# A change to a kernel

A Trainium2 kernel in raw Bass. Each change is traced through the code before it is run; then its result is given, and at the end why.

## The inputs

From the reference program:

~~~python
D_MODEL = 1024
BATCH = 1
SEQ = 256
DEPTH = 2
CHUNK = 64
N_MIXERS = 2
D_FF = 256 * ((8 * D_MODEL // 3 + 255) // 256)
RMS_EPS = 1e-6
L2_EPS = 1e-6
SC_WIDTH = 3
GDN_HEAD_DIM = 128
GDN_K_HEADS = D_MODEL // 128
GDN_V_HEADS = 2 * GDN_K_HEADS
GDN_KEY_DIM = GDN_K_HEADS * GDN_HEAD_DIM
GDN_VAL_DIM = GDN_V_HEADS * GDN_HEAD_DIM
GDN_CONV_WIDTH = 4
GDN_CONV_DIM = 2 * GDN_KEY_DIM + GDN_VAL_DIM
GDN_IN_DIM = GDN_CONV_DIM + GDN_VAL_DIM + 2 * GDN_V_HEADS
N_SC_LAYERS = (DEPTH + 1) // 2
N_GDN_LAYERS = DEPTH // 2
N_NORMS = 6
DEPTH_2 = 1
NSA_HEADS = 8
NSA_KV_HEADS = 2
NSA_HEAD_DIM = 64
NSA_GROUP = NSA_HEADS // NSA_KV_HEADS
NSA_WIDTH = NSA_HEADS * NSA_HEAD_DIM
CMP_BLOCK = 32
CMP_STRIDE = 16
SLC_BLOCK = 64
SLC_TOPK = 16
WINDOW = 512
Q_BLOCK = 128
FORCE_SCORE = 1e4
NEG_INF = -1e30
RWKV_HEADS = 8
RWKV_HEAD_DIM = 64
RWKV_WIDTH = RWKV_HEADS * RWKV_HEAD_DIM
DECAY_RANK = 64
ICLR_RANK = 64
VRES_RANK = 32
GATE_RANK = 128
LNX_EPS = 1e-5 * RWKV_HEAD_DIM
EPS = 1e-6
def setup_inputs(seed=0):
    out = dict(first_inputs(seed))
    for name, value in second_inputs(seed + 1).items():
        if name != "x":
            out[name + "_2"] = value
    return out
def setup_inputs(seed=0):
    import zlib
    import numpy as np
    out = dict(_drawn_inputs(seed))
    spreads = {}
    factors = {'gdn_dt_bias': 53.976,
     'gdn_norm_w': 4.634,
     'qk_gain_2': 8.0,
     'cmp_pe_2': 7.28,
     'rwkv_w_up_2': 4.495,
     'rwkv_k_k_2': 34.162,
     'rwkv_k_a_2': 3.441,
     'rwkv_ln_w_2': 3.864,
     'rwkv_ln_b_2': 23.71,
     'gdn_a_log': 8.0}
    for name, (base, spread) in spreads.items():
        noise = np.random.default_rng([zlib.crc32(name.encode()), seed]).standard_normal(out[name].shape)
        drawn = base * np.exp(spread * noise) if base else spread * noise
        out[name] = __import__('jax').numpy.asarray(drawn.astype(out[name].dtype))
    for name, factor in factors.items():
        out[name] = (out[name] * factor).astype(out[name].dtype)
    return out
~~~

## The kernel

This version passes the check below. Parts that the changes do not touch are left out, as marked.

~~~python
from contextlib import ExitStack
import numpy as np
import concourse.bass as bass
from concourse import mybir
F32 = mybir.dt.float32
F32R = mybir.dt.float32r
ALU = mybir.AluOpType
ACT = mybir.ActivationFunctionType
AX = mybir.AxisListType
P = 128
SEQ = 256
TB = SEQ // P
D = 1024
DC = D // P
D_FF = 2816
FC = D_FF // P
EPS = 1e-6
HEAD = 128
KH, VH = 8, 16
CONV = 4096
ROWS = 2
RAWS, HIGHS = 10, 6
AHEAD = HIGHS - 1
GW = 512
# ... lines 25 to 49 left out
        at = off
# ... lines 51 to 74 left out
    for name, at, n in (("low", 1536, 256), ("k", 512, 512), ("r", 0, 512), ("v", 1024, 512)):
# ... lines 76 to 155 left out
def build(nc, ins, out, stages):
    groups = weight_groups(ins)
    groups = [g for g in groups if g[0].rsplit("_", 1)[0] in stages or g[0] in stages]
    tiles = []
    tiles_of = [[] for _ in groups]
# ... lines 161 to 165 left out
    half_first = {"sc_out": (0, 4, 8), "mix_out": (0, 4, 8), "gdn_out": (0, 8, 12, 16)}
    for gi, g in enumerate(groups):
# ... lines 168 to 179 left out
    first = {}
    for gi, g in enumerate(groups):
        first.setdefault(g[0], gi)
    width = [len(g[2]) * g[3] for g in groups]
    ctx = ExitStack()
    with ctx:
        def sb(name, shape, dt=F32):
            return ctx.enter_context(nc.sbuf_tensor(name, shape, dt))
        def at(name, shape, off, dt=F32):
            return nc.alloc_sbuf_tensor_at(name, shape, dt, offset=off)
        def sem(name):
            return ctx.enter_context(nc.semaphore(name))
        raw_at = (nc.sbuf_base + 31) // 32 * 32
# ... lines 193 to 200 stand in the diff
        hl = at("hl", [P, FC, SEQ], slab_at + FC * SEQ * 4, F32R)
        res = sb("res", [P, TB, D])
        work_at = nc.sbuf_base
        work = sb("work", [P, TB, D])
        gain_at = nc.sbuf_base
        gain = [sb(f"gain{i}", [P, D]) for i in range(2)]
        ident = sb("ident", [P, P])
# ... lines 208 to 216 left out
        gate_s = [[sb(f"gate_s{i}{t}", [P, 256]) for t in range(TB)] for i in range(2)]
        prod = [[sb(f"prod{i}{t}", [P, GW]) for t in range(TB)] for i in range(2)]
        ssq = sb("ssq", [P, TB, 2])
        msq = sb("msq", [P, TB])
        rstd = sb("rstd", [P, TB])
# ... lines 222 to 227 stand in the diff
        for b, part in enumerate(vec_rows):
            r = 0
            for name, _, n in part:
                col[name] = (b, r)
                r += n
        def vcol(name, i):
# ... lines 234 to 249 stand in the diff
        res_in = [[sem(f"res_in{t}{h}") for h in range(2)] for t in range(TB)]
        gain_in = [sem(f"gain_in{i}") for i in range(2)]
# ... lines 252 to 254 left out
        vec_tr = sem("vec_tr")
        vec_ready = sem("vec_ready")
        pre_sq = sem("pre_sq")
        pre_ms = sem("pre_ms")
        pre_rstd = sem("pre_rstd")
# ... lines 260 to 265 left out
        silu_ready = sem("silu_ready")
# ... lines 267 to 269 left out
        conv_half = sem("conv_half")
# ... lines 271 to 276 stand in the diff
        stage_rows = [arena[:, b * P:(b + 1) * P] for b in range(5)]
        class Carve:
            def __init__(self, start, size):
                self.at, self.end = start, start + size
            def __call__(self, name, shape, dt=F32):
                t = at(name, [P] + shape, self.at, dt)
                self.at += 4 * int(np.prod(shape))
                assert self.at <= self.end, name
# ... lines 285 to 311 stand in the diff
        def wait_used(eng, t):
            gi, k0, kn = tiles[t]
            if k0 + kn == groups[gi][4]:
                eng.wait_ge(acc_ready[1], gi + 1)
            else:
                eng.wait_ge(used, early[t + 1])
        def load(sp, t):
            gi, k0, kn = tiles[t]
            n = width[gi]
            _, w, cols, piece, _ = groups[gi]
            if t >= RAWS:
                wait_used(sp, t - RAWS)
# ... lines 324 to 337 left out
        def high_to(act, last):
            while split["high"] <= min(last, len(tiles) - 1):
                t = split["high"]
                gi, _, kn = tiles[t]
                n = kn * width[gi]
                act.wait_ge(landed[t % RAWS], 32 * (t // RAWS + 1))
                if t >= HIGHS:
                    wait_used(act, t - HIGHS)
                nc.scalar.activation(high[t % HIGHS][:, 0:n], raw[t % RAWS][:, 0:n], ACT.Copy).then_inc(high_ready, 1)
                split["high"] += 1
        def low_to(dve, last):
            while split["low"] <= min(last, len(tiles) - 1):
                t = split["low"]
                gi, _, kn = tiles[t]
                n = kn * width[gi]
                dve.wait_ge(high_ready, t + 1)
                nc.vector.tensor_tensor(low[t % RAWS][:, 0:n], raw[t % RAWS][:, 0:n],
                                high[t % HIGHS][:, 0:n].bitcast(F32), ALU.subtract).then_inc(low_ready, 1)
                split["low"] += 1
        def stream_act(act, gi):
            high_to(act, tiles_of[gi][-1] + AHEAD)
        def stream_dve(dve, gi):
            low_to(dve, tiles_of[gi][-1] + AHEAD)
        def tile_products(pe, t, tb, xa, xb, before=None):
            gi, k0, kn = tiles[t]
            n, k = width[gi], groups[gi][4]
            if tb == 0:
# ... lines 365 to 370 stand in the diff
                    before(k0 + kk, tb)
                wh = high[t % HIGHS][:, kk * n:(kk + 1) * n]
                wl = low[t % RAWS][:, kk * n:(kk + 1) * n]
                a, b = (x(k0 + kk, tb) if callable(x) else x[:, k0 + kk, tb * P:(tb + 1) * P] for x in (xa, xb))
# ... lines 375 to 377 left out
            if k0 + kn == k:
                mm.then_inc(acc_ready[tb], 1)
            elif tb == 1:
                mm.then_inc(used, 1)
        def products(pe, gi, xa, xb, before=None, at_=None, then=None, at2=None, then2=None):
            for i, t in enumerate(tiles_of[gi]):
                if then is not None and i == at_:
                    then()
                if then2 is not None and i == at2:
# ... lines 387 to 392 stand in the diff
            for tb in range(TB):
                for i, t in enumerate(ts):
# ... lines 395 to 403 left out
        def last_products(pe, gi, s, xa, xb, before=None, then={}, skip=0):
            body, tail = tail_of(gi)
            for i, t in enumerate(body):
                if i < skip:
                    continue
                if i in then:
                    then[i]()
                for tb in range(TB):
                    tile_products(pe, t, tb, xa, xb, before)
            for t in tail:
                tile_products(pe, t, 0, xa, xb, before)
            for i, t in enumerate(tail):
                if s is not None and i >= len(tail) - 2:
                    turn_x(pe, s, 0, i - len(tail) + 2)
                tile_products(pe, t, 1, xa, xb, before)
        def free_unit(pe, u):
            if u >= 2:
                pe.wait_ge(tr_free[u % 2], u // 2)
        def keep_clock(pe, count, bank=aux[1]):
# ... lines 423 to 434 left out
        def x_high(act, s, tb, hs=range(2)):
# ... lines 436 to 442 left out
        def x_low(dve, s, tb, hs=range(2)):
# ... lines 444 to 451 left out
        def wait_x(pe, s):
            def before(k, tb):
# ... lines 454 to 476 left out
        def branch_square(act, s, c, tb):
            act.wait_ge(acc_ready[tb], s.out + c + 1)
            nc.scalar.activation(prod[c][tb][:, :], at_acc(s.out + c, tb)[:, :], ACT.Square, scale=D ** -0.5 / s.factor,
                                 accum_out=ssq[:, tb, c:c + 1]).then_inc(post_sq[tb], 1)
        def branch_copy(act, s, c, tb):
            act.wait_ge(acc_ready[tb], s.out + c + 1)
            nc.scalar.activation(work[:, tb, c * GW:(c + 1) * GW], at_acc(s.out + c, tb)[:, :],
                                 ACT.Copy).then_inc(left(s.out + c, tb), 1)
        def branch_gain(dve, s, c, tb):
            dve.wait_ge(post_sq[tb], 2 * s.norm + c + 1)
            dve.wait_ge(gain_in[s.norm % 2], 16 * (s.norm // 2 + 1))
            nc.vector.tensor_tensor(work[:, tb, c * GW:(c + 1) * GW], at_acc(s.out + c, tb)[:, :],
                                    gain[s.norm % 2][:, c * GW:(c + 1) * GW], ALU.mult).then_inc(left(s.out + c, tb), 1)
# ... lines 490 to 496 stand in the diff
                branch_gain(dve, s, 1, tb)
                dve.wait_ge(post_rstd, TB * s.norm + tb + 1)
            for c in range(2):
                if s.last:
                    dve.wait_ge(acc_ready[tb], s.out + c + 1)
                    h = res[:, tb, c * GW:(c + 1) * GW]
                    nc.vector.tensor_tensor(h, h, at_acc(s.out + c, tb)[:, :], ALU.add).then_inc(res_ready, 1)
# ... lines 504 to 569 left out
        def silu(act, gi):
            for tb in range(TB):
                act.wait_ge(acc_ready[tb], gi + 1)
                nc.scalar.activation(gate_s[gi % 2][tb][:, :], at_acc(gi, tb)[:, 0:256], ACT.Silu,
                                     scale=prs[:, tb:tb + 1]).then_inc(silu_ready, 1)
        def gate_times_up(dve, gi, sil):
            for tb in range(TB):
                dve.wait_ge(silu_ready, sil + tb + 1)
                nc.vector.scalar_tensor_tensor(prod[gi % 2][tb][:, 0:256], at_acc(gi, tb)[:, 256:512], prs[:, tb:tb + 1],
                                               gate_s[gi % 2][tb][:, :], ALU.mult, ALU.mult).then_inc(left(gi, tb), 1)
        def transpose_prod(pe, gi, u):
            free_unit(pe, u)
            for tb in range(TB):
                wait_left(pe, gi, tb)
            for c in range(2):
                for tb in range(TB):
# ... lines 586 to 591 stand in the diff
            nc.scalar.activation(flat[:, g * 512:(g + 1) * 512], tr[u % 2][:, :], ACT.Copy).then_inc(hh_ready, 1)
        def hidden_low(dve, g, u, hhc):
            dve.wait_ge(hh_ready, hhc + g + 1)
            fh, fl = (x[:, :, :].rearrange("p c t -> p (c t)") for x in (hh, hl))
            s = slice(g * 512, (g + 1) * 512)
            nc.vector.tensor_tensor(fl[:, s], tr[u % 2][:, :], fh[:, s].bitcast(F32), ALU.subtract).then_inc(tr_free[u % 2], 1)
        FG = FC // 2
        class Ffn:
            factor, half_first = 0.5, False
            def __init__(self, name, g0, vector):
                self.name, self.g0, self.gain = name, g0, vector
                self.up, self.out = first[name + "_up"], first[name + "_down"]
                self.head = self.up
# ... lines 605 to 656 stand in the diff
                self.n, self.norm = plan["pre"], plan["post"]
                self.norm_unit = plan["unit"]
                self.unit = plan["unit"] + DC // 2
                plan["pre"] += 1
# ... lines 661 to 665 left out
            def sp(self, sp):
# ... lines 667 to 679 left out
            def pe(self, pe, nxt):
# ... lines 681 to 690 left out
                def before(k, tb):
# ... lines 692 to 695 left out
            def conv_act(self, act, g):
                u = self.unit + g
                act.wait_ge(tr_ready, u + 1)
                for c in range(2):
                    nc.scalar.activation(conv_fm[:, 2 * g + c, :], tr[u % 2][:, c * SEQ:(c + 1) * SEQ], ACT.Copy,
                                         scale=vcol("sc_conv", 2 * DC + 2 * g + c)).then_inc(conv0, 1)
# ... lines 702 to 783 left out
        class Inverse:
# ... lines 785 to 857 left out
            def start_dve(self, dve, r, h):
# ... lines 859 to 870 left out
                for q in range(2):
                    u = self.U(r)[:, p[0] + q:p[-1] + 1:2, 1:64:2]
# ... lines 873 to 879 stand in the diff
            LEAD = 1
            TAIL = ((6, 2), (7, 3), (8, 2), (9, 1))
            FIRST = 2
            VALUES = ({0: ("in", 8), 1: ("taps", 8), 2: ("silu", 8), 3: ("back", 8), 4: ("in", 9), 5: ("taps", 9), 6: ("silu", 9), 7: ("back", 9),
# ... lines 884 to 887 left out
            def __init__(self):
# ... lines 889 to 907 left out
                q0, k0, t0 = arena_at, arena_at + 8192, arena_at + 16384
# ... lines 909 to 942 left out
                self.s_eg = c("gdn_eg", [VH])
                self.s_etail = c("gdn_etail", [VH])
                self.s_nbe = c("gdn_nbe", [VH])
                self.s_qs, self.s_ks, self.s_kr2, self.s_kr = (c("gdn_" + x, [TB, KH]) for x in ("qs", "ks", "kr2", "kr"))
# ... lines 947 to 968 stand in the diff
                self.g_taps = sem("gdn_taps")
# ... lines 970 to 1007 left out
                self.g_oms = sem("gdn_oms")
# ... lines 1009 to 1015 stand in the diff
                self.g_last_t = sem("gdn_last_t")
# ... lines 1017 to 1022 left out
            def sp(self, sp):
                gain_sp(sp, self.norm, ins["norm_g"][1, 3, :])
            def small_sp(self, sp):
                if self.norm:
                    sp.wait_ge(res_ready, 4 * self.norm)
                sp.dma_start(self.s_alog[:, :], ins["gdn_a_log"][0].partition_broadcast(P)).then_inc(self.g_small_in, 16)
                sp.dma_start(self.s_dtb[:, :], ins["gdn_dt_bias"][0].partition_broadcast(P)).then_inc(self.g_small_in, 16)
            def channel_rows_pe(self, pe):
# ... lines 1031 to 1034 left out
                for tb in range(TB):
# ... lines 1036 to 1045 left out
                    mm.then_inc(acc_ready[tb], 1)
# ... lines 1047 to 1055 left out
            def gates_act(self, act):
                gi = self.ba
                for tb in range(TB):
# ... lines 1059 to 1102 stand in the diff
                    gi = self.qk_groups[s // 2]
                    free_unit(pe, u)
# ... lines 1105 to 1110 left out
                    mm.then_inc(tr_ready, 1)
# ... lines 1112 to 1135 left out
            def back_act(self, act, p):
                bank = self.back_bank(p)
# ... lines 1138 to 1144 left out
            def silu_act(self, act, s):
                act.wait_ge(tr_free[(self.unit + s) % 2], (self.unit + s) // 2 + 1)
                x = self.channels(s).rearrange("p c t -> p (c t)")
                nc.scalar.activation(x, x, ACT.Silu).then_inc(self.g_silu, 1)
# ... lines 1149 to 1159 left out
            def norms_dve(self, dve, p):
# ... lines 1161 to 1166 left out
                if p == 3:
                    nc.vector.tensor_scalar(self.s_qe[:, :, :].rearrange("p t (h v) -> p (t h) v", v=2),
                                            self.s_qs[:, :, :].rearrange("p t h -> p (t h)").unsqueeze(2).broadcast_to([P, TB * KH, 2]),
                                            EPS * HEAD, EPS * EPS * HEAD, ALU.mult, ALU.add).then_inc(self.g_qe_ready, 1)
                if p >= 4:
                    nc.vector.tensor_scalar(self.s_ks[:, :, heads], self.s_ks[:, :, heads], EPS, None, ALU.add).then_inc(self.g_ks_ready, 1)
# ... lines 1173 to 1179 stand in the diff
            def key_factors_dve(self, dve):
                dve.wait_ge(self.g_kr_ready, 1)
                nc.vector.tensor_tensor(self.s_br[:, :, :].rearrange("p t (a v) -> p t a v", v=2),
                                        self.s_beta[:, :, :].rearrange("p t (a v) -> p t a v", v=2),
                                        self.s_kr[:, :, :].unsqueeze(3).broadcast_to([P, TB, KH, 2]), ALU.mult).then_inc(self.g_br_ready, 1)
# ... lines 1185 to 1259 left out
            def pe(self, pe, nxt):
                first_products(pe, self)
                self.channel_rows_pe(pe)
                for g in range(1, 4):
# ... lines 1264 to 1270 stand in the diff
                        products(pe, self.qk_groups[g], xh, xl, at_=2, then=lambda: self.pairs_pe(pe, 2 * g - 2))
                    self.pairs_pe(pe, 2 * g - 1)
# ... lines 1273 to 1598 left out
            def spread_pool(self, pool, B):
# ... lines 1600 to 1606 stand in the diff
                    nc.gpsimd.tensor_scalar(self.gm[:, j, :], beyond[:, :], self.s_g[:, tb, h:h + 1], None, ALU.mult).then_inc(self.g_gm_ready, 1)
            def decay_pe(self, pe, B):
                pe.wait_ge(self.g_gm_ready, 8 * B + 8)
                if B == 0:
                    for u in (self.unit + 6, self.unit + 7):
                        pe.wait_ge(tr_free[u % 2], u // 2 + 1)
# ... lines 1613 to 1841 left out
        class Steps:
            def __init__(self, name, order):
                self.sem, self.order, self.n = sem(name), order, 0
                self.at = {x: i + 1 for i, x in enumerate(order)}
            def one(self, name):
                assert self.order[self.n] == name, (self.order[self.n], name)
                self.n += 1
                return 1
# ... lines 1850 to 2013 left out
                            act.wait_ge(self.DV.sem, self.DV.at["kn"])
# ... lines 2015 to 2235 left out
                                                       ALU.mult).then_inc(DV.sem, DV.one(("kn", b, tb) if (b, tb) != (1, 1) else "kn"))
# ... lines 2237 to 2318 left out
                pe.wait_ge(DV.sem, DV.at["kn"])
# ... lines 2320 to 2352 left out
                    pe.wait_ge(DV.sem, DV.at["P", u])
# ... lines 2354 to 2540 left out
                        nc.vector.tensor_scalar(o, o, self.coef[:, u % 2, i:i + 1], None, ALU.mult).then_inc(DV.sem, DV.one(("P", u, b, tb) if i < 3 else ("P", u)))
# ... lines 2542 to 2651 left out
                act.wait_ge(AC.sem, AC.at["kk", 3])
# ... lines 2653 to 3151 left out
            def silu_act(self, act, g):
                u = self.unit + 2 * g
                act.wait_ge(tr_free[u % 2], u // 2 + 1)
                a = self.conv[g % 2][0]
                nc.scalar.activation(a[:, :, :], a[:, :, :], ACT.Silu).then_inc(self.silu_done, 1)
# ... lines 3157 to 3163 left out
            def place(self, x, g):
                x = x[:, :, :].rearrange("p c t -> p (c t)")
                return x[:, g * 512:(g + 1) * 512]
            def high_act(self, act, g):
                act.wait_ge(self.y_done, g + 1)
                nc.scalar.activation(self.place(hh, g), self.y[g % 2][:, :], ACT.Copy).then_inc(self.high_done, 1)
# ... lines 3170 to 3229 left out
        for s_, nxt in follow:
            s_.last = nxt is None
        def rows_start(eng, b, sem_):
            r = 0
            for _, rows, n in vec_rows[b]:
                for c in range(P // rows.shape[1]):
                    eng.dma_start(stage_rows[b][r:r + n, c * rows.shape[1]:(c + 1) * rows.shape[1]], rows).then_inc(sem_, 16)
                r += n
        def x_start(eng, tb):
            for h in range(2):
# ... lines 3240 to 3259 stand in the diff
        for s_ in order:
            if isinstance(s_, (GatedDelta, Mixer)):
                small[tiles_of[s_.head + 3][0]].append(s_.small_sp)
        for s_, nxt in follow:
# ... lines 3264 to 3266 left out
        def _(sp):
# ... lines 3268 to 3284 left out
        def _(pool):
# ... lines 3286 to 3321 left out
        @block.scalar
# ... lines 3323 to 3329 stand in the diff
            x_high(act, order[0], 0, (1,))
            high_to(act, 4)
# ... lines 3332 to 3338 left out
        def _(dve):
            dve.wait_ge(vec_ready, 1)
# ... lines 3341 to 3351 left out
        def _(pe):
            pe.wait_ge(ident_ready, 1)
# ... lines 3354 to 3360 stand in the diff
            for s_, nxt in follow:
# ... lines 3362 to 3368 left out
def kernel(**inputs):
# ... lines 3370 to 3373 left out
    for name in _NAMES:
        a = np.ascontiguousarray(inputs[name])
        arrays[f"in_{name}"] = a
        ins[name] = nc.dram_tensor(f"in_{name}", a.shape, mybir.dt.from_np(a.dtype), kind="ExternalInput").ap()
# ... lines 3378 to 3381 left out
~~~

## The check

Each version is built for the chip and then run in the instruction-level simulator with its race detector on. The run must end, and the outputs must be finite and agree with the reference within bounds. A version can fail by a data race, a semaphore race, a deadlock, NaN or inf, wrong values, a read of memory that it has not written, or a refusal by the build. The simulator fills memory that was never written with NaN and refuses most reads of bytes that still belong to an earlier tile.

## Change 1, to the kernel above

~~~diff
--- before.py
+++ after.py
@@ -193,8 +193,8 @@
         raw = [sb(f"raw{i}", [P, ROWS * GW]) for i in range(RAWS)]
         low = [at(f"low{i}", [P, ROWS * GW], raw_at + i * ROWS * GW * 4, F32R) for i in range(RAWS)]
         high = [sb(f"high{i}", [P, ROWS * GW], F32R) for i in range(HIGHS)]
-        xh = sb("xh", [P, DC, SEQ], F32R)
-        xl = sb("xl", [P, DC, SEQ], F32R)
+        xhl = sb("xhl", [P, 2, DC, SEQ], F32R)
+        xh, xl = xhl[:, 0], xhl[:, 1]
         slab_at = nc.sbuf_base
         slab = sb("slab", [P, 2 * FC * SEQ])
         hh = at("hh", [P, FC, SEQ], slab_at, F32R)
@@ -222,6 +222,7 @@
         pss = sb("pss", [P, TB])
         pms = sb("pms", [P, TB])
         prs = sb("prs", [P, TB])
+        peps = sb("peps", [P, TB])
         vec_rows = column_rows(ins)
         vec = sb("vec", [P, 5 * P])
         col = {}
@@ -234,16 +235,16 @@
             b, r = col[name]
             at_ = b * P + r
             return vec[:, at_ + i:at_ + i + 1] if isinstance(i, int) else vec[:, bass.ds(i + at_, 1)]
-        acc = [[ctx.enter_context(nc.psum_tensor(f"acc{i}{t}", [P, GW], F32)) for t in range(TB)] for i in range(2)]
-        banks = acc[0] + acc[1]
-        tr = [ctx.enter_context(nc.psum_tensor(f"tr{i}", [P, GW], F32)) for i in range(2)]
-        aux = [ctx.enter_context(nc.psum_tensor(f"aux{i}", [P, GW], F32)) for i in range(2)]
+        pairs = [ctx.enter_context(nc.psum_tensor(n, [P, 2, GW], F32)) for n in ("acc0", "acc1", "tr", "aux")]
+        acc0, acc1, tr, aux = ([p[:, i, :] for i in range(2)] for p in pairs)
+        acc = [acc0, acc1]
+        banks = acc0 + acc1 + aux
         landed = [sem(f"landed{i}") for i in range(RAWS)]
         high_ready = sem("high_ready")
         low_ready = sem("low_ready")
         used = sem("used")
         acc_ready = [sem(f"acc_ready{t}") for t in range(TB)]
-        acc_free = [sem(f"acc_free{i}") for i in range(2 * TB)]
+        acc_free = [sem(f"acc_free{i}") for i in range(3 * TB)]
         tr_ready = sem("tr_ready")
         tr_free = [sem(f"tr_free{i}") for i in range(2)]
         rows_in = [sem("rows_in_first"), sem("rows_in_rest")]
@@ -271,6 +272,14 @@
         sc_hh = sem("sc_hh")
         sc_hl = sem("sc_hl")
         stored = sem("stored")
+        eps_ready = sem("eps_ready")
+        lo_ready = sem("lo_ready")
+        summed = sem("summed")
+        gate_scaled = sem("gate_scaled")
+        gate_silu = sem("gate_silu")
+        hidden_ready = sem("hidden_ready")
+        hidden_hh = sem("hidden_hh")
+        hidden_hl = sem("hidden_hl")
         arena_at = nc.sbuf_base
         arena = sb("arena", [P, 10 * 1024])
         lvfull = arena[:, 1024:1024 + 384].rearrange("p (l c) -> p l c", l=6)
@@ -285,27 +294,46 @@
                 return t
         conv_fm = arena[:, 0:DC * SEQ].rearrange("p (c t) -> p c t", c=DC)
         y_fm = [arena[:, (DC + 2 * i) * SEQ:(DC + 2 * i + 2) * SEQ] for i in range(2)]
-        place, earlier, count = [], [], [0] * 4
+        c = Carve(arena_at + 8 * 1024, 18 * 1024)
+        lows = [c(f"lows{i}", [4, SEQ]) for i in range(2)]
+        sums = [c(f"sums{i}", [4, SEQ]) for i in range(2)]
+        rb = c("rb", [SEQ])
+        place, earlier, count = [], [], [0] * 6
+        turned_nth, summed_before, turned_count, on_acc = {}, {}, 0, [0] * 4
         for gi, g in enumerate(groups):
-            if g[0] == "gdn_vz":
+            up = g[0] in ("ffn00_up", "ffn01_up", "ffn10_up", "ffn11_up")
+            if up and gi > first[g[0]]:
+                turned_nth[gi] = turned_count
+                turned_count += 1
+                place.append([])
+                if (gi - first[g[0]]) % 2:
+                    on_acc = [turned_count] * 4
+                earlier.append(list(count))
+                continue
+            if up:
+                place.append([4, 5])
+            elif g[0] == "gdn_vz":
                 place.append([0, 1])
             elif first.get("mix_low", len(groups)) <= gi <= first.get("mix_pn0", -1):
                 place.append([0, 1])
             elif g[0] == "gdn_out":
                 place.append([2 * (gi - first["gdn_out"]) + t for t in range(TB)])
             else:
-                low_pair = gi == 0 or 2 in place[-1] or 3 in place[-1]
+                low_pair = not place[-1] or 2 in place[-1] or 3 in place[-1]
                 place.append([0, 1] if low_pair else [2, 3])
             earlier.append([count[b] for b in place[gi]])
             for b in place[gi]:
                 count[b] += 1
+                if b < 4 and on_acc[b]:
+                    summed_before[gi] = on_acc[b]
+                    on_acc[b] = 0
         def at_acc(gi, tb):
             return banks[place[gi][tb]]
         def left(gi, tb):
             return acc_free[place[gi][tb]]
         def wait_left(eng, gi, tb):
             eng.wait_ge(left(gi, tb), earlier[gi][tb] + 1)
-        plan = dict(unit=0, pre=0, post=0, sil=0, hhc=0)
+        plan = dict(unit=0, pre=0, post=0, sil=0, hhc=0, ffn=0)
         early = [0]
         for gi, k0, kn in tiles:
             early.append(early[-1] + (k0 + kn < groups[gi][4]))
@@ -365,6 +393,8 @@
                 pe.wait_ge(low_ready, t + 1)
             if k0 == 0 and earlier[gi][tb]:
                 pe.wait_ge(left(gi, tb), earlier[gi][tb])
+            if k0 == 0 and tb == 0 and gi in summed_before:
+                pe.wait_ge(summed, 2 * summed_before[gi])
             o = at_acc(gi, tb)[:, 0:n]
             for kk in range(kn):
                 if before is not None:
@@ -387,6 +417,23 @@
                     then2()
                 for tb in range(TB):
                     tile_products(pe, t, tb, xa, xb, before)
+        def turned_products(pe, gi, two, then={}):
+            k = groups[gi][4]
+            for i, t in enumerate(tiles_of[gi]):
+                if i in then:
+                    then[i]()
+                _, k0, kn = tiles[t]
+                pe.wait_ge(low_ready, t + 1)
+                for c in range(4):
+                    o = two[c // 2][:, c % 2, :]
+                    for kk in range(kn):
+                        cols = slice(kk * GW + c * P, kk * GW + (c + 1) * P)
+                        nc.tensor.matmul(o, high[t % HIGHS][:, cols], xhl[:, :, k0 + kk, :], start=(k0 + kk == 0), stop=False)
+                        mm = nc.tensor.matmul(o[:, 0:SEQ], low[t % RAWS][:, cols], xh[:, k0 + kk, :], start=False, stop=(k0 + kk == k - 1))
+                    if k0 + kn == k and c % 2:
+                        mm.then_inc(acc_ready[c // 2], 1)
+                    elif c == 3:
+                        mm.then_inc(used, 1)
         def first_products(pe, s):
             before = wait_x(pe, s)
             ts = tiles_of[s.head]
@@ -490,7 +537,10 @@
         def branch_add(dve, s, tb):
             if s.norm is not None:
                 dve.wait_ge(post_sq[tb], 2 * s.norm + 2)
-                nc.vector.tensor_scalar(msq[:, tb:tb + 1], ssq[:, tb, 1:2], ssq[:, tb, 0:1], EPS / s.factor ** 2,
+                if s.unscaled is not None:
+                    dve.wait_ge(eps_ready, s.unscaled + 1)
+                nc.vector.tensor_scalar(msq[:, tb:tb + 1], ssq[:, tb, 1:2], ssq[:, tb, 0:1],
+                                        EPS / s.factor ** 2 if s.unscaled is None else peps[:, tb:tb + 1],
                                         ALU.add, ALU.add).then_inc(post_ms, 1)
                 if s.half_first:
                     branch_gain(dve, s, 0, tb)
@@ -586,6 +636,11 @@
                     mm = nc.tensor.transpose(tr[u % 2][:, c * SEQ + tb * P:c * SEQ + (tb + 1) * P],
                                              prod[gi % 2][tb][:, c * P:(c + 1) * P], ident[:, :])
             mm.then_inc(tr_ready, 1)
+        def gate_times_up_unscaled(dve, gi, sil):
+            for tb in range(TB):
+                dve.wait_ge(silu_ready, sil + tb + 1)
+                nc.vector.tensor_tensor(prod[gi % 2][tb][:, 0:256], at_acc(gi, tb)[:, 256:512], gate_s[gi % 2][tb][:, :],
+                                        ALU.mult).then_inc(left(gi, tb), 1)
         def hidden_high(act, g, u):
             act.wait_ge(tr_ready, u + 1)
             flat = hh[:, :, :].rearrange("p c t -> p (c t)")
@@ -605,52 +660,142 @@
                 self.n, self.norm, self.sil, self.hhc = plan["pre"], plan["post"], plan["sil"], plan["hhc"]
                 self.norm_unit = plan["unit"]
                 self.unit = plan["unit"] + DC // 2
+                self.unscaled = plan["ffn"]
+                plan["ffn"] += 1
                 plan["pre"] += 1
                 plan["post"] += 1
-                plan["unit"] += DC // 2 + FG
-                plan["sil"] += 2 * FG
-                plan["hhc"] += FG
+                plan["unit"] += DC // 2 + (2 if self.n else 4)
+                plan["sil"] += 2
+                plan["hhc"] += 1
+            def two(self, g):
+                return (pairs[0], pairs[1]) if g % 2 else (pairs[2], pairs[3])
+            def groups_done(self, g):
+                return turned_nth[self.up + g] + 1
             def sp(self, sp):
                 gain_sp(sp, self.norm, self.gain)
+            def factors_pe(self, pe):
+                u = self.unit + 1
+                free_unit(pe, u)
+                pe.wait_ge(pre_rstd, TB * (self.n + 1))
+                for tb in range(TB):
+                    mm = nc.tensor.transpose(tr[u % 2][:, tb * P:(tb + 1) * P], prs[:, tb:tb + 1].broadcast_to([P, P]), ident[:, :])
+                mm.then_inc(tr_ready, 1)
+            def first_turned_pe(self, pe, g):
+                gi = self.up + g
+                if g == 1:
+                    for b in range(4):
+                        if earlier[gi][b]:
+                            pe.wait_ge(acc_free[b], earlier[gi][b])
+                elif g == 2:
+                    for b in (4, 5):
+                        pe.wait_ge(acc_free[b], earlier[gi][b])
+                    last = self.unit + (1 if self.n else 3)
+                    for u in (last - 1, last):
+                        pe.wait_ge(tr_free[u % 2], u // 2 + 1)
+                if g > 2:
+                    pe.wait_ge(summed, 2 * self.groups_done(g - 2))
             def pe(self, pe, nxt):
                 first_products(pe, self)
-                if self.n == 0:
-                    rest_of_vec_pe(pe)
                 for g in range(1, FG):
-                    products(pe, self.up + g, xh, xl)
-                    transpose_prod(pe, self.up + g - 1, self.unit + g - 1)
+                    self.first_turned_pe(pe, g)
+                    then = {}
+                    if g == 1:
+                        then = {1: lambda: transpose_prod(pe, self.up, self.unit), 2: lambda: self.factors_pe(pe)}
+                        if self.n == 0:
+                            then[3] = lambda: rest_of_vec_pe(pe, self.unit + 2)
+                    turned_products(pe, self.up + g, self.two(g), then)
                 def before(k, tb):
-                    u = self.unit + k // 2
                     if k % 2 == 0 and tb == 0:
-                        pe.wait_ge(tr_free[u % 2], u // 2 + 1)
-                last = lambda: transpose_prod(pe, self.up + FG - 1, self.unit + FG - 1)
-                last_products(pe, self.out, nxt, hh, hl, before, {2: last})
+                        if k == 0:
+                            pe.wait_ge(tr_free[self.unit % 2], self.unit // 2 + 1)
+                        else:
+                            pe.wait_ge(hidden_hl, self.groups_done(k // 2))
+                last_products(pe, self.out, nxt, hh, hl, before)
+            def factors_act(self, act):
+                u = self.unit + 1
+                act.wait_ge(tr_ready, u + 1)
+                nc.scalar.activation(rb[:, :], tr[u % 2][:, 0:SEQ], ACT.Copy).then_inc(tr_free[u % 2], 1)
+            def low_halves_act(self, act, g):
+                for i, p in enumerate(self.two(g)):
+                    act.wait_ge(acc_ready[i], self.up + g + 1)
+                    nc.scalar.activation(lows[g % 2][:, 2 * i:2 * i + 2, :], p[:, :, SEQ:], ACT.Copy).then_inc(lo_ready, 1)
+            def silu_act(self, act, g):
+                act.wait_ge(gate_scaled, self.groups_done(g))
+                x = sums[g % 2][:, 0:2, :]
+                nc.scalar.activation(x, x, ACT.Silu).then_inc(gate_silu, 1)
+            def place(self, x, g):
+                return x[:, 2 * g:2 * g + 2, :]
+            def high_act(self, act, g):
+                act.wait_ge(hidden_ready, self.groups_done(g))
+                nc.scalar.activation(self.place(hh, g), sums[g % 2][:, 2:4, :], ACT.Copy).then_inc(hidden_hh, 1)
             def act(self, act, nxt):
                 rms_known(act, self)
                 for g in range(FG):
-                    stream_act(act, self.up + g)
-                    silu(act, self.up + g)
-                    if g:
-                        hidden_high(act, g - 1, self.unit + g - 1)
-                    if self.n == 0 and g == 0:
-                        rest_of_vec_act(act)
-                high_to(act, tiles_of[self.out][1] + AHEAD)
-                hidden_high(act, FG - 1, self.unit + FG - 1)
+                    gi = self.up + g
+                    ahead = tiles_of[gi][-1] + AHEAD
+                    stream_act(act, gi)
+                    if g == 0:
+                        silu(act, gi)
+                        continue
+                    if g == 1:
+                        hidden_high(act, 0, self.unit)
+                        self.factors_act(act)
+                        if self.n == 0:
+                            rest_of_vec_act(act, self.unit + 2)
+                    self.low_halves_act(act, g)
+                    high_to(act, ahead + 1)
+                    self.silu_act(act, g)
+                    high_to(act, ahead + 2)
+                    self.high_act(act, g)
                 between_act(act, self, nxt)
+            def unscaled_dve(self, dve):
+                dve.wait_ge(pre_ms, TB * (self.n + 1))
+                nc.vector.tensor_scalar(peps[:, :], pms[:, :], EPS / self.factor ** 2, None, ALU.mult).then_inc(eps_ready, 1)
+            def sums_dve(self, dve, g):
+                n = self.groups_done(g)
+                for i, p in enumerate(self.two(g)):
+                    dve.wait_ge(lo_ready, 2 * n - 1 + i)
+                    if i == 0 and g > 2:
+                        dve.wait_ge(hidden_hl, n - 2)
+                    nc.vector.tensor_tensor(sums[g % 2][:, 2 * i:2 * i + 2, :], p[:, :, 0:SEQ], lows[g % 2][:, 2 * i:2 * i + 2, :],
+                                            ALU.add).then_inc(summed, 1)
+            def low_dve(self, dve, g):
+                dve.wait_ge(hidden_hh, self.groups_done(g))
+                nc.vector.tensor_tensor(self.place(hl, g), sums[g % 2][:, 2:4, :], self.place(hh, g).bitcast(F32),
+                                        ALU.subtract).then_inc(hidden_hl, 1)
             def dve(self, dve, nxt):
                 rms_known(dve, self)
+                self.unscaled_dve(dve)
                 for g in range(FG):
-                    stream_dve(dve, self.up + g)
-                    gate_times_up(dve, self.up + g, self.sil + 2 * g)
-                    if g:
-                        hidden_low(dve, g - 1, self.unit + g - 1, self.hhc)
-                low_to(dve, tiles_of[self.out][1] + AHEAD)
-                hidden_low(dve, FG - 1, self.unit + FG - 1, self.hhc)
+                    gi = self.up + g
+                    ahead = tiles_of[gi][-1] + AHEAD
+                    stream_dve(dve, gi)
+                    if g == 0:
+                        gate_times_up_unscaled(dve, gi, self.sil)
+                        continue
+                    if g == 1:
+                        hidden_low(dve, 0, self.unit, self.hhc)
+                    self.sums_dve(dve, g)
+                    low_to(dve, ahead + 2)
+                    self.low_dve(dve, g)
                 between_dve(dve, self, nxt)
+            def gate_pool(self, pool, g):
+                n = self.groups_done(g)
+                x = sums[g % 2]
+                if g == 1:
+                    u = self.unit + 1
+                    pool.wait_ge(tr_free[u % 2], u // 2 + 1)
+                pool.wait_ge(summed, 2 * n - 1)
+                nc.gpsimd.tensor_tensor(x[:, 0:2, :], x[:, 0:2, :], rb[:, :].unsqueeze(1).broadcast_to([P, 2, SEQ]), ALU.mult).then_inc(gate_scaled, 1)
+                pool.wait_ge(gate_silu, n)
+                pool.wait_ge(summed, 2 * n)
+                nc.gpsimd.tensor_tensor(x[:, 2:4, :], x[:, 2:4, :], x[:, 0:2, :], ALU.mult).then_inc(hidden_ready, 1)
             def pool(self, pool, nxt):
+                for g in range(1, FG):
+                    self.gate_pool(pool, g)
                 between_pool(pool, self, nxt)
         class ShortConv:
-            factor, half_first = 1.0, True
+            factor, half_first, unscaled = 1.0, True, None
             def __init__(self):
                 self.cv, self.b, self.out = first["sc_cv"], first["sc_b"], first["sc_out"]
                 self.head = self.cv
@@ -873,7 +1018,7 @@
                     nc.vector.tensor_tensor(u, u, self.X[:, q, p[0] // 2:p[0] // 2 + n, :], ALU.subtract).then_inc(self.u_ready, 1)
         class GatedDelta:
             NB = KH // 2
-            factor, half_first = 1.0, True
+            factor, half_first, unscaled = 1.0, True, None
             FILL = (13 * (1,),) + 2 * ((2, 1, 1, 1, 1, 1, 1, 1, 1, 1, 1, 2, 1),) + (
                 (1, 1, 1, 1, 1, 1, 1, 1, 1, 1, 1, 2, 1),)
             LAST = (2, 2, 1, 1, 1, 1, 2, 2, 0)
@@ -947,22 +1092,11 @@
                 self.s_br, self.s_br2, self.s_qe = (c("gdn_" + x, [TB, VH]) for x in ("br", "br2", "qe"))
                 self.oss, self.orn = c("gdn_oss", [TB, VH]), c("gdn_orn", [TB, VH])
                 self.nrs = c("gdn_nrs", [4])
-                self.g_nrs = sem("gdn_nrs")
                 self.g_small_in = sem("gdn_small_in")
-                self.g_e1 = sem("gdn_e1")
-                self.g_ax = sem("gdn_ax")
-                self.g_axn = sem("gdn_axn")
-                self.g_absx = sem("gdn_absx")
-                self.g_e2 = sem("gdn_e2")
-                self.g_ln = sem("gdn_ln")
-                self.g_beta1 = sem("gdn_beta1")
-                self.g_beta_ready = sem("gdn_beta_ready")
-                self.g_ea = sem("gdn_ea")
-                self.g_g_ready = sem("gdn_g_ready")
-                self.g_sp = sem("gdn_sp")
+                self.GA = Steps("gdn_gates_act", [("e1", 0), ("e1", 1), "ea", "e2", "ln"])
+                self.GD = Steps("gdn_gates_dve", ["nrs", ("x", 0), ("x", 1), "axn", "absx", "beta1", "beta", "sp", "g"])
                 self.g_G_psum = sem("gdn_G_psum")
                 self.g_ba_psum = sem("gdn_ba_psum")
-                self.g_x_ready = sem("gdn_x_ready")
                 self.g_eg_ready = sem("gdn_eg_ready")
                 self.g_nbe_ready = sem("gdn_nbe_ready")
                 self.g_tap3 = sem("gdn_tap3")
@@ -1009,7 +1143,6 @@
                 self.g_orn_ready = sem("gdn_orn_ready")
                 self.g_o_normed = sem("gdn_o_normed")
                 self.g_o_gated = sem("gdn_o_gated")
-                self.g_zsilu = sem("gdn_zsilu")
                 self.g_zhh = sem("gdn_zhh")
                 self.inv = Inverse("gdn_inv", (range(8),), 6, lambda r: self.A[r % 2], lambda r: self.Uc[r % 2], self.T, self.X,
                                    ((aux[0],),), ((aux[1], banks[3]),))
@@ -1059,44 +1192,44 @@
                     act.wait_ge(acc_ready[tb], gi + 1)
                     nc.scalar.activation(self.sq[0][0:2 * VH, tb * P:(tb + 1) * P], at_acc(gi, tb)[0:2 * VH, 0:P],
                                          ACT.Copy).then_inc(left(gi, tb), 1)
-                act.wait_ge(self.g_nrs, 1)
+                act.wait_ge(self.GD.sem, self.GD.at["nrs"])
                 act.wait_ge(self.g_ba_psum, 1)
                 for tb in range(TB):
                     nc.scalar.activation(self.s_e[:, tb, 0:VH], aux[1][:, 64 + 2 * VH * tb:64 + 2 * VH * tb + VH], ACT.Exp,
-                                         scale=self.nrs[:, tb:tb + 1]).then_inc(self.g_e1, 1)
+                                         scale=self.nrs[:, tb:tb + 1]).then_inc(self.GA.sem, self.GA.one(("e1", tb)))
                 act.wait_ge(self.g_small_in, 32)
-                nc.scalar.activation(self.s_alog[:, :], self.s_alog[:, :], ACT.Exp).then_inc(self.g_ea, 1)
-                act.wait_ge(self.g_absx, 1)
-                nc.scalar.activation(self.s_e[:, :, VH:2 * VH], self.s_e[:, :, 2 * VH:3 * VH], ACT.Exp, scale=-1.0).then_inc(self.g_e2, 1)
-                act.wait_ge(self.g_e2, 1)
-                nc.scalar.activation(self.s_e[:, :, VH:2 * VH], self.s_e[:, :, VH:2 * VH], ACT.Ln, bias=1.0).then_inc(self.g_ln, 1)
+                nc.scalar.activation(self.s_alog[:, :], self.s_alog[:, :], ACT.Exp).then_inc(self.GA.sem, self.GA.one("ea"))
+                act.wait_ge(self.GD.sem, self.GD.at["absx"])
+                nc.scalar.activation(self.s_e[:, :, VH:2 * VH], self.s_e[:, :, 2 * VH:3 * VH], ACT.Exp, scale=-1.0).then_inc(self.GA.sem, self.GA.one("e2"))
+                act.wait_ge(self.GA.sem, self.GA.at["e2"])
+                nc.scalar.activation(self.s_e[:, :, VH:2 * VH], self.s_e[:, :, VH:2 * VH], ACT.Ln, bias=1.0).then_inc(self.GA.sem, self.GA.one("ln"))
             def decay_sums_act(self, act):
                 act.wait_ge(self.g_G_psum, 1)
                 nc.scalar.activation(self.s_eg[:, :], aux[1][:, 0:VH], ACT.Exp).then_inc(self.g_eg_ready, 1)
                 nc.scalar.activation(self.s_etail[:, :], aux[1][:, VH:2 * VH], ACT.Exp).then_inc(self.g_eg_ready, 1)
             def gates_dve(self, dve):
-                nc.vector.tensor_scalar(self.nrs[:, 0:TB], prs[:, :], -1.0, None, ALU.mult).then_inc(self.g_nrs, 1)
+                nc.vector.tensor_scalar(self.nrs[:, 0:TB], prs[:, :], -1.0, None, ALU.mult).then_inc(self.GD.sem, self.GD.one("nrs"))
                 dve.wait_ge(self.g_small_in, 32)
-                dve.wait_ge(self.g_e1, TB)
+                dve.wait_ge(self.GA.sem, self.GA.at["e1", 1])
                 for tb in range(TB):
                     nc.vector.scalar_tensor_tensor(self.s_x[:, tb, :], aux[1][:, 64 + 2 * VH * tb + VH:64 + 2 * VH * (tb + 1)],
-                                                   prs[:, tb:tb + 1], self.s_dtb[:, :], ALU.mult, ALU.add).then_inc(self.g_x_ready, 1)
-                dve.wait_ge(self.g_x_ready, TB)
-                nc.vector.tensor_scalar(self.s_e[:, :, 2 * VH:3 * VH], self.s_x[:, :, :], -1.0, None, ALU.mult).then_inc(self.g_axn, 1)
-                dve.wait_ge(self.g_axn, 1)
+                                                   prs[:, tb:tb + 1], self.s_dtb[:, :], ALU.mult, ALU.add).then_inc(self.GD.sem, self.GD.one(("x", tb)))
+                dve.wait_ge(self.GD.sem, self.GD.at["x", 1])
+                nc.vector.tensor_scalar(self.s_e[:, :, 2 * VH:3 * VH], self.s_x[:, :, :], -1.0, None, ALU.mult).then_inc(self.GD.sem, self.GD.one("axn"))
+                dve.wait_ge(self.GD.sem, self.GD.at["axn"])
                 nc.vector.tensor_tensor(self.s_e[:, :, 2 * VH:3 * VH], self.s_e[:, :, 2 * VH:3 * VH], self.s_x[:, :, :],
-                                        ALU.max).then_inc(self.g_absx, 1)
-                nc.vector.tensor_scalar(self.s_beta[:, :, :], self.s_e[:, :, 0:VH], 1.0, None, ALU.add).then_inc(self.g_beta1, 1)
-                dve.wait_ge(self.g_beta1, 1)
-                nc.vector.reciprocal(self.s_beta[:, :, :], self.s_beta[:, :, :]).then_inc(self.g_beta_ready, 1)
-                dve.wait_ge(self.g_ln, 1)
+                                        ALU.max).then_inc(self.GD.sem, self.GD.one("absx"))
+                nc.vector.tensor_scalar(self.s_beta[:, :, :], self.s_e[:, :, 0:VH], 1.0, None, ALU.add).then_inc(self.GD.sem, self.GD.one("beta1"))
+                dve.wait_ge(self.GD.sem, self.GD.at["beta1"])
+                nc.vector.reciprocal(self.s_beta[:, :, :], self.s_beta[:, :, :]).then_inc(self.GD.sem, self.GD.one("beta"))
+                dve.wait_ge(self.GA.sem, self.GA.at["ln"])
                 nc.vector.scalar_tensor_tensor(self.s_x[:, :, :], self.s_x[:, :, :], 0.0, self.s_e[:, :, VH:2 * VH],
-                                               ALU.max, ALU.add).then_inc(self.g_sp, 1)
-                dve.wait_ge(self.g_sp, 1)
-                dve.wait_ge(self.g_ea, 1)
+                                               ALU.max, ALU.add).then_inc(self.GD.sem, self.GD.one("sp"))
+                dve.wait_ge(self.GD.sem, self.GD.at["sp"])
+                dve.wait_ge(self.GA.sem, self.GA.at["ea"])
                 nc.vector.scalar_tensor_tensor(self.s_g[:, :, :], self.s_x[:, :, :], -1.0,
                                                self.s_alog[:, :].unsqueeze(1).broadcast_to([P, TB, VH]),
-                                               ALU.mult, ALU.mult).then_inc(self.g_g_ready, 1)
+                                               ALU.mult, ALU.mult).then_inc(self.GD.sem, self.GD.one("g"))
             def pairs_pe(self, pe, s):
                 if s < 8:
                     u = self.unit + s
@@ -1173,7 +1306,7 @@
                     dve.wait_ge(self.g_ks_ready, B + 1)
                     nc.vector.reciprocal(self.s_kr2[:, :, heads], self.s_ks[:, :, heads]).then_inc(self.g_kr2_ready, 1)
                     dve.wait_ge(self.g_kr2_ready, B + 1)
-                    dve.wait_ge(self.g_beta_ready, 1)
+                    dve.wait_ge(self.GD.sem, self.GD.at["beta"])
                     nc.vector.tensor_tensor(self.s_br2[:, :, vheads].rearrange("p t (a v) -> p t a v", a=2),
                                             self.s_beta[:, :, vheads].rearrange("p t (a v) -> p t a v", a=2),
                                             self.s_kr2[:, :, heads].unsqueeze(3).broadcast_to([P, TB, 2, 2]), ALU.mult).then_inc(self.g_br2_ready, 1)
@@ -1264,7 +1397,7 @@
                     if g == 1:
                         products(pe, self.qk_groups[g], xh, xl, at_=1, then=lambda: self.turn_gates_pe(pe), at2=2,
                                  then2=lambda: self.pairs_pe(pe, 0))
-                        pe.wait_ge(self.g_g_ready, 1)
+                        pe.wait_ge(self.GD.sem, self.GD.at["g"])
                         nc.tensor.matmul(aux[1][:, 0:VH], upto[:, :], self.s_g[:, 1, :], start=True, stop=True)
                         nc.tensor.matmul(aux[1][:, VH:2 * VH], beyond[:, :], self.s_g[:, 0, :], start=True, stop=True).then_inc(self.g_G_psum, 1)
                     else:
@@ -1600,7 +1733,7 @@
                 if B:
                     pool.wait_ge(self.g_D_psum, 2 * B - 1)
                 else:
-                    pool.wait_ge(self.g_g_ready, 1)
+                    pool.wait_ge(self.GD.sem, self.GD.at["g"])
                 for j in range(8):
                     a, v, tb = j // 4, j // 2 % 2, j % 2
                     h = 4 * B + 2 * a + v
@@ -3240,20 +3373,25 @@
                 eng.dma_start(res[:, tb, h * GW:(h + 1) * GW], ins["x"][0, tb * P:(tb + 1) * P, h * GW:(h + 1) * GW]).then_inc(res_in[tb][h], 16)
         def rows_count(parts):
             return 16 * sum(P // x[1].shape[1] for b in parts for x in vec_rows[b])
-        def vec_turn(pe, b):
+        def vec_turn(pe, bank, at_, b):
             n = sum(x[2] for x in vec_rows[b])
-            nc.tensor.transpose(aux[b // 4][:, b % 4 * P:b % 4 * P + n], stage_rows[b][0:n, :], ident[0:n, 0:n]).then_inc(vec_tr, 1)
-        def vec_copy(act, b):
+            return nc.tensor.transpose(bank[:, at_:at_ + n], stage_rows[b][0:n, :], ident[0:n, 0:n])
+        def vec_copy(act, bank, at_, b):
             n = sum(x[2] for x in vec_rows[b])
-            nc.scalar.activation(vec[:, b * P:b * P + n], aux[b // 4][:, b % 4 * P:b % 4 * P + n], ACT.Copy).then_inc(vec_ready, 1)
-        def rest_of_vec_pe(pe):
+            return nc.scalar.activation(vec[:, b * P:b * P + n], bank[:, at_:at_ + n], ACT.Copy)
+        def rest_of_vec_pe(pe, unit):
             pe.wait_ge(rows_in[1], rows_count(range(1, 5)))
-            for b in range(1, 5):
-                vec_turn(pe, b)
-        def rest_of_vec_act(act):
-            act.wait_ge(vec_tr, 5)
-            for b in range(1, 5):
-                vec_copy(act, b)
+            for u in (unit, unit + 1):
+                free_unit(pe, u)
+                b = 1 + 2 * (u - unit)
+                vec_turn(pe, tr[u % 2], 0, b)
+                vec_turn(pe, tr[u % 2], P, b + 1).then_inc(tr_ready, 1)
+        def rest_of_vec_act(act, unit):
+            for u in (unit, unit + 1):
+                act.wait_ge(tr_ready, u + 1)
+                b = 1 + 2 * (u - unit)
+                vec_copy(act, tr[u % 2], 0, b).then_inc(vec_ready, 1)
+                vec_copy(act, tr[u % 2], P, b + 1).then_inc(tr_free[u % 2], 1)
         small = {}
         for s_ in order:
             small.setdefault(tiles_of[s_.head + 3 if s_.head + 3 < len(groups) else s_.head][0], []).append(s_.sp)
@@ -3323,7 +3461,7 @@
         def _(act):
             x_start(act, 0)
             act.wait_ge(vec_tr, 1)
-            vec_copy(act, 0)
+            vec_copy(act, aux[0], 0, 0).then_inc(vec_ready, 1)
             act.wait_ge(vec_ready, 1)
             x_high(act, order[0], 0, (0,))
             high_to(act, 0)
@@ -3354,7 +3492,7 @@
             pe.wait_ge(consts, 2)
             keep_clock(pe, 8)
             pe.wait_ge(rows_in[0], rows_count([0]))
-            vec_turn(pe, 0)
+            vec_turn(pe, aux[0], 0, 0).then_inc(vec_tr, 1)
             for h in range(2):
                 turn_x(pe, order[0], 0, h)
             keep_clock(pe, 8)
~~~

### Trace

1. The diff, in order.
   - `xh`, `xl` become views of one `xhl` [P,2,DC,SEQ]. `peps` [P,2] is new.
   - PSUM becomes four [P,2,GW] pairs; `banks` gains `aux` as 4 and 5, with two more `acc_free`.
   - Eight semaphores are added. `lows`, `sums` and `rb` are carved from `arena`.
   - `place`/`earlier` get a new rule, with `summed_before`. `tile_products` gains a wait on `summed`.
   - `turned_products` is new; `branch_add` takes `peps`; `gate_times_up_unscaled` is new.
   - `Ffn` is rewritten over PE, ACT, DVE and Pool, with new unit counts.
   - GDN gate semaphores become `Steps` GA and GD.
   - The vector rows of blocks 1 to 4 turn through `tr` units rather than `aux`.

2. Space. Each PSUM pair is 4 KiB per partition and there are four: 16 KiB, exactly the eight banks. The carve holds 2·4096 + 2·4096 + 1024 = 17408 of 18432 bytes, at arena bytes 8192 to 25600 of 40960. `stage_rows` ends at byte 2560, so its DMA does not meet the carve. SBUF grows only by `peps`, 8 bytes a partition before alignment. Semaphores: 8 + 2 + 2 added, 14 removed.

3. Turned matmul. Output `two[c // 2][:, c % 2, :]` is one bank, 512 fp32. The stationary operand is 128 weight columns and the moving operand `xhl[:, :, k0 + kk, :]` has 2·256 columns. Does low·xh land correctly? It goes to columns 0:256 with `start=False`, over bits set by the first matmul, so it accumulates. `start` is true only at k=0, once per bank, and each c has its own bank. Columns 256:512 are not written by the `stop` matmul; the Trainium skill's PSUM page says last_mm has no observable effect on hardware. Chunks c=0,1 are gate and 2,3 are up, matching the 0:256 / 256:512 split that `silu` uses.

4. Values. `factors_pe` transposes broadcast `prs`, giving rb[m,n]=prs[n], the per-token factor. The gate is multiplied by `rb` before Silu; up stays unscaled. Group 0 does the same with `scale=prs`. The hidden value therefore lacks one factor prs per token. It cancels in the post norm if epsilon becomes EPS/factor²/prs², which is what `peps` forms from `pms`. The producer of `pms` is left out; `pre_ms` at TB·(n+1) orders it.

5. Groups and counts. FG=11, turned g=1..10. For the first FFN `groups_done` is 1..10, for the second 11..20. `acc_ready[0]` rises at c=1 and `[1]` at c=3 of the last tile; `used` rises at c=3 of the others. Thus `wait_used` keeps its meaning. `lo_ready` and `summed` rise twice a group: waits 2n−1 and 2n fit. `silu_ready` rises 2 per FFN and `hh_ready` 1, matching `plan`.

6. Bank reuse. g odd uses acc0/acc1, g even uses tr/aux.
   - g=1 waits acc_free 0..3 from the earlier branch.
   - g=2 waits acc_free 4 and 5 for group 0, and the last two tr units.
   - g=3 waits summed ≥ 2·groups_done(1) = 2.
   - g=10 waits for g=8's sums.
   - Down groups sit in [0,1] and [2,3], and `summed_before` makes both wait for g=9, summed ≥ 18.

   Can the next norm's `turn_x` hit tr while g=10 is read? It runs in the tail after k=20, whose `before` waits hidden_hl ≥ 10, itself after the sums of g=10. Closed.

7. Bank collisions. DVE reads pair i only after lo_ready 2n−1+i, that is after ACT's read of it. PE meanwhile writes the other parity's pairs, or pair 1 after acc_ready[0]. In group 0, DVE reads aux after `silu_ready`. Closed.

8. SBUF reuse. `sums[g%2]` is rewritten after hidden_hl ≥ n−2, and behind that stand the Pool product, hh and hl. `lows[g%2]` at g=3 is rewritten by ACT after acc_ready, which follows PE's wait for the sums of g=1. The RAW pairs between engines run summed, gate_scaled, gate_silu, hidden_ready, hidden_hh, hidden_hl. Pool's second operation waits both gate_silu n and summed 2n. It touches no PSUM. `rb` is written by ACT and Pool waits tr_free for unit+1.

9. Deadlock at g=1 of the first FFN, tiles 5..8. `stream_act` goes to tile 13, which waits for the use of tile 7. Is tile 7 reachable before ACT does `hidden_high`? Before tile 6 PE needs only the products of group 0 and a free unit; before tile 7 `factors_pe` needs the preceding tr unit free and pre_rstd. Neither needs `hidden_high`. Only at tile 8 does `rest_of_vec_pe` wait for unit's release by `hidden_low`, and by then ACT has passed. `unit+3` waits `factors_act`, also passed. ACT then waits tile 8 at `ahead+1` and tile 9 at `ahead+2`; tile 9 needs tr and group 0 released, both done earlier in ACT and DVE order. This closes with no tile to spare.

10. Deadlock at the end. With L the last up tile, high_to(L+7) waits for L+1, the first down tile. That needs hidden chunks of group 0 and summed 18, not g=10. DVE's low_to(L+7) follows the same high tiles. Middle g=5: `ahead+2` waits for g=6's first tile, which needs the sums of g=4, already issued. Closed.

11. Vector rows. Does `vec_ready` fall short? It now reaches 3 rather than 5. Each printed wait asks 1. `vec_copy` of b=2 and 4 raises tr_free, which PE awaits before g=2, so later users follow it through PE. Any wait elsewhere for 5 is left out and is not assumed.

12. Group 0 in aux. The first write of aux[0] follows ACT's `vec_copy`, since `x_high` comes later on ACT and PE needs xh. `keep_clock` on aux[1] is PE's own.

13. Steps. DVE calls run nrs, x0, x1, axn, absx, beta1, beta, sp, g; ACT calls run e1,0, e1,1, ea, e2, ln. Both match their lists, so the asserts hold, and each wait names the producer that the old semaphore did. `s.unscaled` is read only under `s.norm is not None`; the three printed classes set it, while Mixer's norm lines are left out.

14. Weighing. No printed line leads to a failure. The riskiest access is PE's reuse of tr/aux, closed by the tr_free, acc_free and `summed` waits together with hidden_hl at k=20; the tightest progress point is tile 7 in step 9. What remains is in left-out lines: other `vec_ready` waits, Mixer's attributes, the changed unit parity. The forecast is a pass.

Verdict before the run: it passes the check (chance of passing: 72 in 100).

### Result

The version passed the check. It also gave the right result on a Trainium2 chip.

## Why change 1 passed

A near version read memory that it had not written, or went out of bounds:

~~~text
RuntimeError: Attempt to read data for sbuf tensor xhl_59 (id: 34) accessed memory that's potentially conflicting with
  - xh (line 187, 
~~~

From that version to this one:

~~~diff
--- before.py
+++ after.py
@@ -194,8 +194,6 @@
         low = [at(f"low{i}", [P, ROWS * GW], raw_at + i * ROWS * GW * 4, F32R) for i in range(RAWS)]
         high = [sb(f"high{i}", [P, ROWS * GW], F32R) for i in range(HIGHS)]
-        x_at = (nc.sbuf_base + 31) // 32 * 32
-        xh = sb("xh", [P, DC, SEQ], F32R)
-        xl = sb("xl", [P, DC, SEQ], F32R)
-        xhl = at("xhl", [P, 2, DC, SEQ], x_at, F32R)
+        xhl = sb("xhl", [P, 2, DC, SEQ], F32R)
+        xh, xl = xhl[:, 0], xhl[:, 1]
         slab_at = nc.sbuf_base
         slab = sb("slab", [P, 2 * FC * SEQ])
~~~

The place most likely to break is the new reader name. `turned_products` streams `xhl[:, :, k0 + kk, :]`, the high and low halves together, while the rest of the code works on `xh` and `xl`. Here `xhl = sb("xhl", [P, 2, DC, SEQ], F32R)` is the one allocation and `xh, xl = xhl[:, 0], xhl[:, 1]` are views of it. Whatever fills `xh` or `xl` therefore fills `xhl` under its own name.

The near version allocated `xh` and `xl` separately and laid `xhl` over them with `at("xhl", ..., x_at, F32R)`. Its run stopped at a read of `xhl_59`, "potentially conflicting with" `xh`. The bytes were held by `xh`, and the read came through another tensor. The rule comes from the message and the stated check, which refuses most reads of bytes that still belong to an earlier tile. The instruction is not named; likely it is the moving operand in `turned_products`, the printed reader of `xhl`.

The kernel before the change had no `xhl` and read each half under its own name. Whether the near version would compute correctly on a chip is not run.

Two other risks are met in printed lines: bank reuse between turned groups by `pe.wait_ge(summed, 2 * self.groups_done(g - 2))`, and the missing row factor by `peps`, which is formed from `pms`, whose producer is left out.

The trace in hindsight. The deciding point was touched but never tested: step 1 records that `xh` and `xl` become views, and step 3 uses `xhl` without asking under which name its bytes are written. Steps 3 to 10 treat the real hazards of accumulation, scaling, banks and progress. The numbers of steps 2 to 10 recount: 17408 bytes, waits 2n−1 and 2n, tile 7 for tile 13, `summed` 18.

Step 8 orders `lows` and `sums` inside one FFN only; it does not ask about `y_fm`, which also starts at arena byte 8192. Steps 4, 11 and 13 rested in part on left-out lines (`pms`, other `vec_ready` waits, Mixer), and step 6's tail on the unprinted `tail_of`. The pass, and the right result on the chip, settle those doubts for this version.

To carry over. When a change adds a combined tensor over two existing buffers, check that all names are views of one allocation; a second allocation placed at the same address makes the simulator refuse most reads through the name that did not write the bytes.
